# A change to a kernel

A Trainium2 kernel in Tile. Each change is traced through the code before it is run; then its result is given, and at the end why.

## The inputs

From the reference program:

~~~python
D_MODEL = 1024
BATCH = 1
SEQ = 2048
DEPTH = 2
N_META = 16
BLOCK = 128
N_PAD = BLOCK - N_META
NORM_EPS = 1e-6
NEG = -1e30
SB_HEADS = 8
SB_DIM = 64
SB_WIDTH = SB_HEADS * SB_DIM
MLA_HEADS = 8
MLA_Q_LORA = 256
MLA_KV_LORA = 128
MLA_NOPE = 64
MLA_ROPE = 32
MLA_V = 64
MLA_WIDTH = MLA_HEADS * MLA_V
ROPE_BASE = 10000.0
SWA_HEADS = 16
SWA_KV_HEADS = 2
SWA_DIM = 64
SWA_WINDOW = 128
SWA_WIDTH = SWA_HEADS * SWA_DIM
EVEN_SPLITS = [SB_WIDTH, SB_WIDTH, SB_WIDTH, SB_WIDTH,
               MLA_Q_LORA, MLA_KV_LORA, MLA_ROPE, MLA_WIDTH]
EVEN_IN = sum(EVEN_SPLITS)
EVEN_OUT = SB_WIDTH + MLA_WIDTH
ODD_SPLITS = [SWA_WIDTH, SWA_KV_HEADS * SWA_DIM, SWA_KV_HEADS * SWA_DIM, SWA_WIDTH]
ODD_IN = sum(ODD_SPLITS)
ODD_OUT = SWA_WIDTH
kernel_name = "hybrid_stickbreak_mla_swa_meta"
_drawn_inputs = setup_inputs
def setup_inputs(seed: int = 0) -> dict:
    key = jax.random.key(seed)
    ks = jax.random.split(key, 13)
    ne = (DEPTH + 1) // 2
    no = DEPTH // 2
    f32 = jnp.float32
    def w(k, shape, fan_in):
        return jax.random.normal(k, shape, f32) * (fan_in ** -0.5)
    def gain(k, shape):
        return 1.0 + 0.05 * jax.random.normal(k, shape, f32)
    return {
        "x": jax.random.normal(ks[0], (BATCH, SEQ, D_MODEL), f32),
        "meta": jax.random.normal(ks[1], (N_META, D_MODEL), f32),
        "norm_g": gain(ks[2], (DEPTH, D_MODEL)),
        "final_g": gain(ks[3], (D_MODEL,)),
        "ev_w_in": w(ks[4], (ne, D_MODEL, EVEN_IN), D_MODEL),
        "ev_q_norm_g": gain(ks[5], (ne, MLA_Q_LORA)),
        "ev_kv_norm_g": gain(ks[6], (ne, MLA_KV_LORA)),
        "ev_w_uq": w(ks[7], (ne, MLA_Q_LORA, MLA_HEADS * (MLA_NOPE + MLA_ROPE)), MLA_Q_LORA),
        "ev_w_ukv": w(ks[8], (ne, MLA_KV_LORA, MLA_HEADS * (MLA_NOPE + MLA_V)), MLA_KV_LORA),
        "ev_w_out": w(ks[9], (ne, EVEN_OUT, D_MODEL), EVEN_OUT),
        "od_w_in": w(ks[10], (no, D_MODEL, ODD_IN), D_MODEL),
        "od_sinks": 0.5 * jax.random.normal(ks[11], (no, SWA_HEADS), f32),
        "od_w_out": w(ks[12], (no, ODD_OUT, D_MODEL), ODD_OUT),
    }
def setup_inputs(seed=0):
    import zlib
    import numpy as np
    out = dict(_drawn_inputs(seed))
    spreads = {}
    factors = {'meta': 2.861, 'ev_q_norm_g': 8.0, 'ev_kv_norm_g': 8.0, 'od_sinks': 11.127}
    for name, (base, spread) in spreads.items():
        noise = np.random.default_rng([zlib.crc32(name.encode()), seed]).standard_normal(out[name].shape)
        drawn = base * np.exp(spread * noise) if base else spread * noise
        out[name] = __import__('jax').numpy.asarray(drawn.astype(out[name].dtype))
    for name, factor in factors.items():
        out[name] = (out[name] * factor).astype(out[name].dtype)
    return out
~~~

## The kernel

This version passes the check below. Parts that the changes do not touch are left out, as marked.

~~~python
import heapq
from contextlib import ExitStack
import numpy as np
import concourse.bass as bass
import concourse.tile as tile
from concourse import mybir
F32 = mybir.dt.float32
F32R = mybir.dt.float32r
AF = mybir.ActivationFunctionType
ALU = mybir.AluOpType
AX = mybir.AxisListType
PSUM = bass.MemoryType.PSUM
# ... lines 13 to 18 left out
PAD = 10
BK = 122
BC = BK + 1
NB = 17
NT = BK * NB
assert PAD + NMETA + SEQ == NT
# ... lines 25 to 27 left out
EV = [512, 512, 512, 512, 256, 128, 32, 512]
EO = [0] + list(np.cumsum(EV))
OH, OD_ = 16, 64
QB = 108
NQB = 19
WIN = 252
EPS = 1e-6
NEG = -1e30
CW = 32.0
MOFF = 384.0
QG = [(0, 1), (1, 5), (5, 9), (9, 13), (13, 17)]
DG = [(0, 4), (4, 8), (8, 11), (11, 14), (14, 17)]
GW = 4 * BK
def constants():
    f = np.float32
    c = {}
# ... lines 44 to 55 stand in the diff
    te[1:BC, 1:] = -(i[:, None] >= i[None, :]).astype(f)
    c["tri"] = te
    ms = np.zeros((P, BK), f)
    ms[1:BC] = np.where(i[:, None] < i[None, :], 0, NEG)
    c["ms"] = ms
    c["mk"], c["mk0"] = mk, mk0
    names = list(c)
    pack = np.concatenate([c[n] for n in names], axis=1)
    off, o = {}, 0
    for n in names:
        off[n] = (o, o + c[n].shape[1])
        o += c[n].shape[1]
    crow = np.zeros((5, 4, NT), f)
    crow[0, 0::2] = 1
    crow[1, 0::2] = -MOFF
    crow[1, 0::2, :PAD] = -2.0 ** 99
    crow[4, 0::2] = 1
    half = ROPE // 2
    inv = np.power(f(10000.0), -np.arange(half, dtype=f) / f(half)).astype(f)
    pos = np.maximum(np.arange(NT) - PAD, 0).astype(f)
    ang = pos[None, :] * inv[:, None]
    cos, sin = (x.astype(f) for x in (np.cos(ang), np.sin(ang)))
    ropek = np.concatenate([cos, cos, -sin, sin], 0)
    ropeq = np.tile(np.stack([cos, sin], 1), (MH, 1, 1))
    slopes = np.power(f(2.0), f(-8.0) * (np.arange(OH, dtype=f) + f(1)) / f(OH)).astype(f)
    bias = np.zeros((3, QB, WIN), f)
    q = np.arange(QB)[:, None]
    w = np.arange(WIN)[None, :]
    srel = w - NMETA - 128
    d = (q - srel).astype(f)
    for v, lo in enumerate((0, -QB, -100000)):
        ok = (d >= 0) & (d < 128) & (srel >= lo) & (w >= NMETA)
        bias[v] = np.where(ok, -d, NEG)
        bias[v, :, :NMETA] = -(q + NMETA - np.arange(NMETA)[None, :]).astype(f)
    slo = np.zeros((P, 8 + 2 * OH), f)
# ... lines 91 to 94 left out
    return dict(crow=crow, pack=pack, off=off, ropek=ropek, ropeq=ropeq, bias=bias, slo=slo, slopes=slopes)
# ... lines 96 to 106 left out
def attention_plan():
    ops = []
    def buf(ring):
        b = Buf()
        b.ring, b.users = ring, 0
        return b
    def op(kind, s, m, eng, cost, deps, acq=(), rel=(), alt=None, late=()):
        o = Op()
        o.kind, o.s, o.m, o.eng, o.cost, o.alt = kind, s, m, eng, cost, alt
        o.deps = [(d, HEAD.get((d.kind, kind), 0)) for d in deps if d is not None] + [(d, DMA_NS) for d in late]
        o.acq, o.rel, o.outs = acq, [], []
        for b in rel:
            use(o, b)
        ops.append(o)
        return o
    def use(o, b):
# ... lines 123 to 131 stand in the diff
        return n / 1.2 + 85
    def gps(n):
        return n * 2.1 + 190
    groups = [(p, g) for p in range(NPAIR) for g in (4, 3, 2, 1, 0)]
    qk_s = qk_m = None
    q_ends, done, gdone, i = [], {}, [], 0
    for gi, (p, g) in enumerate(groups):
        G = Group()
        G.p, G.g, G.i = p, g, gi
        G.b0, G.b1 = QG[g]
        G.n = (G.b1 - G.b0) * BK
        G.acc = [None, None]
# ... lines 144 to 150 stand in the diff
            s.first, s.last = t == 0, t == G.b1 - 1
            s.bs, s.bm = G.b1 - 1 - t, t
            s.js, s.jm = max(s.bs - G.b0, 0) * BK, max(s.bm - G.b0, 0) * BK
            s.ns, s.nm = G.n - s.js, G.n - s.jm
            s.zp, s.sp, s.h, s.l, s.a, s.ms, s.pt = ([None, None] for _ in range(7))
            late_s, late_m = ([x] if s.first and x else [] for x in gate)
            if p and g == 4:
                for late, b in ((late_s, s.bs), (late_m, s.bm)):
                    late += next(done[p - 1, x] for x in RELOAD if group_of(b) in RELOAD[x])
# ... lines 160 to 167 stand in the diff
                o = op("lo", s, m, "Pool", gps(s.ns), [o], [b_l], [b_sp], alt=("DVE", 2.2 * dve(s.ns)))
                o = tri[m] = op("tri", s, m, "PE", pe(2, s.ns), [o], rel=[b_h, b_l])
# ... lines 170 to 184 stand in the diff
                    acc[m], b_acc[m] = x, b_p
                else:
                    o = op("acc", s, m, "Pool", gps(s.nm), [x, acc[m]], rel=[b_p], alt=("DVE", 2.2 * dve(s.nm)))
                    acc[m] = o
                    if t == 1:
# ... lines 190 to 200 stand in the diff
                done[p, g].append(op("rm", s, 0, "Pool", gps(G.n), [o, og], rel=[b_og, b_rd]))
                gdone.append(done[p, g])
            prev = s
            i += 1
        q_ends.append((qk_s, qk_m))
    for o in ops:
        for d, w in o.deps:
            d.outs.append((o, w))
    return ops
# ... lines 210 to 218 stand in the diff
       ("Pool", "ACT"): 80}
def list_schedule(ops, rank=RANK, move=MOVE, rings=RINGS):
    engines = ("PE", "ACT", "DVE", "Pool")
    held = {r: [] for r in rings}
    users, wait, rt, pri = {}, {}, {}, {}
    ready = {e: [] for e in engines}
    for i, o in enumerate(ops):
        wait[o], rt[o] = len(o.deps), 0
        pri[o] = (o.s.i + rank[o.kind] + rank["head"] * o.m, i)
        for b in o.rel:
            users[b] = b.users
        if not o.deps:
            ready[o.eng].append(o)
    busy = {e: 0 for e in engines}
    out, events, tick, now = [], [], 0, 0
    while len(out) < len(ops):
        again = True
        while again:
            again = False
            for e in engines:
# ... lines 239 to 241 left out
                for src in engines:
                    for o in ready[src]:
                        own = src == e
                        if rt[o] > now or not own and (not o.alt or o.alt[0] != e or busy[src] - now < move[o.kind]):
# ... lines 246 to 248 left out
                        k = (pri[o][0] + (0 if own else rank["other"]), pri[o][1])
                        if best is None or k < best[0]:
                            best = (k, o, src)
                if best:
                    _, o, src = best
                    ready[src].remove(o)
# ... lines 255 to 257 left out
                    busy[e] = now + (o.cost if src == e else o.alt[1])
# ... lines 259 to 264 left out
        while True:
            now, _, what, x = heapq.heappop(events)
# ... lines 267 to 284 left out
def build(tc, a, off, upto=99):
    nc = tc.nc
    V, S, G, T = nc.vector, nc.scalar, nc.gpsimd, nc.tensor
# ... lines 288 to 300 left out
    def pool(st, name, bufs, space=None, right=False):
        kw = dict(reuse_waits="tile") if space != DRAM else {}
# ... lines 303 to 313 left out
    d_sk = [dt_(f"d_sk{p}", [64, 4, NB * BC], F32R) for p in range(NPAIR)]
# ... lines 315 to 317 left out
    d_v = dt_("d_v", [BC, NB, 512])
    d_mv = dt_("d_mv", [BK, NB, 512])
    d_sg = [dt_(f"d_sg{p}", [P, NT]) for p in range(8)]
    d_og = [dt_(f"d_og{g}", [P, 8, (b1 - b0) * BK]) for g, (b0, b1) in enumerate(QG)]
# ... lines 322 to 329 left out
    ident = cst.tile([P, P], F32, name="ident")
# ... lines 331 to 339 left out
    def split(hi, lo, src, heng=None, leng=None):
        (heng or V).tensor_copy(hi, src)
        (leng or G).tensor_tensor(lo, src, f(hi), op=ALU.subtract)
# ... lines 343 to 345 left out
    def dense(ps, wh, wl, xh, xl, c0, c1, m0, m1, hook=None):
        k_n = wh.shape[1]
        o = ps[:m1 - m0, :c1 - c0]
        for k in range(k_n):
            T.matmul(o, wh[:, k, m0:m1], xh[:, k, c0:c1], start=(k == 0), stop=False)
            T.matmul(o, wh[:, k, m0:m1], xl[:, k, c0:c1], start=False, stop=False)
            T.matmul(o, wl[:, k, m0:m1], xh[:, k, c0:c1], start=False, stop=(k == k_n - 1))
# ... lines 353 to 355 left out
    def dense_tm(ps, xh, xl, r0, r1, wh, wl, c0, c1):
        k_n = wh.shape[1]
        o = ps[:r1 - r0, :c1 - c0]
        for k in range(k_n):
            T.matmul(o, xh[:, k, r0:r1], wh[:, k, c0:c1], start=(k == 0), stop=False)
            T.matmul(o, xh[:, k, r0:r1], wl[:, k, c0:c1], start=False, stop=False)
            T.matmul(o, xl[:, k, r0:r1], wh[:, k, c0:c1], start=False, stop=(k == k_n - 1))
        return o
    def silu(pool_, ps, n):
        g = pool_.tile([P, 512], F32, tag="sl", name="sl", bufs=2)[:, :n]
        V.tensor_scalar(g, ps, -1.0, 88.0, op0=ALU.mult, op1=ALU.min)
# ... lines 367 to 369 left out
        V.tensor_tensor(g, ps, g, op=ALU.mult)
        return g
    def load_w(wp, rp, src, c0, n, g, segs=None, eng=None):
        raw = rp.tile([P, KT, P], F32, tag="raw", name="raw")[:, :, :n]
        for (s0, s1, o0) in (segs or [(c0, c0 + n, 0)]):
            dma(raw[:, :, o0:o0 + s1 - s0], src[:, s0:s1].rearrange("(k p) c -> p k c", p=P))
        if g is not None:
            (eng or G).tensor_tensor(raw, raw, g.unsqueeze(2).to_broadcast([P, KT, n]), op=ALU.mult)
        wh = wp.tile([P, KT, P], F32R, tag="wh", name="wh")[:, :, :n]
        wl = wp.tile([P, KT, P], F32R, tag="wl", name="wl")[:, :, :n]
        split(wh, wl, raw)
        return wh, wl
    b2 = ExitStack()
    MSC = float((NOPE + ROPE) ** -0.5)
    plan = list_schedule(attention_plan())
    groups = sorted({o.s.G.i: o.s.G for o in plan}.values(), key=lambda g: g.i)
    slots = dict(big=0, small=0)
    KS = {}
    p0, p1 = off["tri"][0], off["mk0"][1]
    def open_b2():
        nonlocal qps, kp0, cp, rnd
        qps = [pool(b2, "qp0", 1), None]
        cp_ = pool(b2, "cp", 1)
# ... lines 393 to 400 stand in the diff
            alloc_k(0, g, "early")
        load_qs(groups[0])
        load_k(0, 4, mla=False)
        load_qm(groups[0])
        load_k(0, 0, sb=False)
        load_mk(0, 1)
    qps = kp0 = kps = cp = None
    rnd = {}
    def C(n):
        return cp[:, off[n][0] - p0:off[n][1] - p0]
    def early(p, g, x):
        return p == 0 and (x in (0, 2) if g == 4 else x in (1, 3) if g == 0 else x == 1 and g == 1)
    def alloc_k(p, g, when="all"):
        nb = QG[g][1] - QG[g][0]
        w, size = ("small", 2) if g == 0 else ("big", 5)
# ... lines 416 to 419 left out
        for x, (t, sh, dt) in enumerate((("k", [P, 4, nb * BC], F32R), ("mk", [98, 4, nb * BK], F32R),
# ... lines 421 to 425 left out
    def load_mk(p, g):
        c0, c1 = QG[g][0] * BK, QG[g][1] * BK
        mk = KS[p, g][2]
        for m in range(2):
            dma(mk[0:64, 2 * m:2 * m + 2], d_mk[:, NPAIR * m + p, :, c0:c1])
        dma(mk[64:98], d_kr[:, :, c0:c1])
    def load_mv(p, g):
        dma(KS[p, g][4][:BK], d_mv[:, QG[g][0]:QG[g][1], p * P:(p + 1) * P])
    def load_k(p, g, sb=True, mla=True):
        c0, c1 = QG[g][0] * BK, QG[g][1] * BK
        _, k, mk, v, mv = KS[p, g]
        if sb:
            for j in range(2):
                dma(k[64 * j:64 * j + 64], d_sk[p][:, :, QG[g][0] * BC:QG[g][1] * BC])
# ... lines 440 to 442 left out
        if sb:
            dma(v[:BC], d_v[:, QG[g][0]:QG[g][1], p * P:(p + 1) * P])
    def load_qs(G):
        c0, n = G.b0 * BK, G.n
        G.q = qps[G.i % 2].tile([P, 2, GW], F32R, tag="q", name="q")
        dma(G.q[:, :, :n], d_sq[G.p][:, :, c0:c0 + n])
    def load_qm(G):
        c0, n = G.b0 * BK, G.n
        G.mq = qps[G.i % 2].tile([98, 4, GW], F32R, tag="mq", name="mq")
# ... lines 452 to 455 left out
    with ExitStack() as st:
# ... lines 457 to 461 left out
        ust.enter_context(tc.manual_schedule(engines={E_.PE, E_.Activation, E_.DVE, E_.Pool, E_.SP}))
# ... lines 463 to 473 left out
        with ExitStack() as st2:
# ... lines 475 to 481 left out
            def load_x0(b):
                xt = xts[b] = tmp.tile([P, D], F32, tag="xt", name="xt", bufs=3)
                if b == 0:
                    V.memset(xt[0:32], 0.0)
                    dma(xt[32:BK], a["x"][0, 32 - PAD - NMETA:BK - PAD - NMETA])
                    dma(xt[PAD + NMETA:32], a["x"][0, 0:32 - PAD - NMETA])
                    dma(xt[PAD:PAD + NMETA], a["meta"])
                else:
                    r = b * BK - PAD - NMETA
                    dma(xt[:BK], a["x"][0, r:r + BK])
            def scale0(b):
# ... lines 493 to 497 left out
                V.tensor_scalar(xt[:BK], xt[:BK], sq[:BK], None, op0=ALU.mult)
            def trans0(b):
                tps[b] = [ps_t.tile([P, 512], F32, tag="nt", name="nt") for _ in range(2)]
                xt = xts.pop(b)
                for k in range(KT):
                    T.transpose(tps[b][k // 4][:, (k % 4) * BK:(k % 4 + 1) * BK], xt[:BK, k * P:(k + 1) * P],
                                ident[:BK, :BK])
            def evac0(b):
                tp, c = tps.pop(b), slice(b * BK, (b + 1) * BK)
                for j in range(2):
# ... lines 508 to 512 left out
                    for i, k in enumerate(k4):
                        V.scalar_tensor_tensor(xl[:, k, c], o[i], g[i], f(xh[:, k, c]), op0=ALU.mult, op1=ALU.subtract)
# ... lines 515 to 535 left out
            dma(ident, a["pack"][:, off["ident"][0]:off["ident"][1]])
# ... lines 537 to 540 left out
            for t, src in ((gT[1], a["norm_g"][1]), (qng, a["ev_q_norm_g"][0]), (kng, a["ev_kv_norm_g"][0])):
                dma(t, src.rearrange("(k p) -> p k", p=P))
            warm = ps_v.tile([P, 512], F32, tag="v", name="warm")
            for i in range(14):
                T.matmul(warm[:, :P], ones, ones, start=(i == 0), stop=(i == 13))
# ... lines 546 to 590 left out
        def col0(i):
            kind, p = COLS[i]
            return dict(q=EO[0], k=EO[1], g=EO[3], m=EO[7])[kind] + p * P
        def col_w(i):
            return load_w(wp, rp, win, col0(i), P, None)
        def col_unit(i, w, b0, b1, tmp, hook=None, stg=None):
            kind, p = COLS[i]
            c0, c1 = b0 * BK, b1 * BK
# ... lines 599 to 606 left out
            if kind == "k":
                u = t[:, :, :(b1 - b0) * BC].rearrange("p s (b c) -> p s b c", c=BC)
                G.memset(f(u[:, :, :, 0:1]), 0.0)
                hi, lo = (u[:, i, :, 1:] for i in range(2))
                o = o.rearrange("p (b c) -> p b c", c=BK)
            else:
                hi, lo = (t[:, i, :n] for i in range(2))
            S.activation(hi, o, AF.Copy, scale=x)
            V.scalar_tensor_tensor(lo, o, x, f(hi), op0=ALU.mult, op1=ALU.subtract)
# ... lines 616 to 619 left out
            else:
                for m in range(2):
                    dma(d_sk[p][:, 2 * m:2 * m + 2, b0 * BC:b1 * BC], t[64 * m:64 * m + 64, :, :(b1 - b0) * BC])
        with ExitStack() as st2:
# ... lines 624 to 629 left out
            def rope_evac(x1, x2, c1, c2, op, n, t, t12=(("rt1", tmp, 1), ("rt2", tmp, 1))):
                m = x1.shape[0]
                t1, t2 = (y.tile([P, 512], F32, tag=x, name=x, bufs=z)[:m, :n] for x, y, z in t12)
                V.tensor_tensor(t1, x1, c1, op=ALU.mult)
                V.tensor_tensor(t2, x2, c2, op=ALU.mult)
                V.tensor_tensor(t1, t1, t2, op=op)
                split(t[:m, 0, :n], t[:m, 1, :n], t1)
            def latent(ws, c0, n, before=None, between=None):
                nk = len(ws)
                cf, sq = [], []
                for j in range(nk):
# ... lines 641 to 648 left out
                    (V if j else G).tensor_tensor(q[:, :n], c[:, :n], c[:, :n], op=ALU.mult)
                    cf.append(c)
                    sq.append(q)
                if nk == 2:
                    V.tensor_tensor(sq[0][:, :n], sq[0][:, :n], sq[1][:, :n], op=ALU.add)
                return cf, sq[0]
            def latent_norm(cp_, cf, sq, gs, n):
                nk = len(cf)
                ss = ps_x.tile([P, 512], F32, tag="x", name="pss")
                T.matmul(ss[:, :n], ones, sq[:, :n], start=True, stop=True)
# ... lines 659 to 663 left out
                for j in range(nk):
                    V.scalar_tensor_tensor(cf[j][:, :n], cf[j][:, :n], gs[:, j:j + 1], r[:, :n],
                                           op0=ALU.mult, op1=ALU.mult)
                    split(ch[:, j, :n], cl[:, j, :n], cf[j][:, :n], leng=(V, G)[j])
                return ch, cl
            def kr_unit(w, c0, n):
                ps = ps_x.tile([P, 512], F32, tag="x", name="pskr")
                for k in range(KT):
                    both = (ps[:, :n], w[:, k], xh[:, k, c0:c0 + n])
                    high = (ps[0:64, :n], w[:, k, 0:64], xl[:, k, c0:c0 + n])
                    for i, x in enumerate((both, high) if k == 0 else (high, both)):
                        T.matmul(*x, start=(k == 0 and i == 0), stop=(k == KT - 1 and i == 1), skip_group_check=True)
                return ps
            def kr_out(ps, c0, n, tab):
# ... lines 678 to 681 left out
                V.tensor_tensor(t0[0:64, :n], ps[0:64, :n], u[0:64, :n], op=ALU.add)
                rope_evac(t0[0:32, :n], t0[32:64, :n], tab[0:32, 0, :n], tab[32:64, 0, :n], ALU.add, n, t)
                for i in range(2):
                    dma(d_kr[0:32, 2 * i:2 * i + 2, c0:c0 + n], t[:, :, :n])
            def up_nope(w, ch, cl, c0, n, dst):
                dv = dst.rearrange("r (m p) s c -> r m p s c", m=2)
                for pp in range(2):
                    t = stage(n)
                    for i in range(2):
                        p = 2 * pp + i
# ... lines 692 to 694 left out
                    for m in range(2):
                        dma(dv[0:64, m, 2 * pp:2 * pp + 2, :, c0:c0 + n].rearrange("r p s c -> r (p s) c"),
                            t[64 * m:64 * m + 64].rearrange("r p s c -> r (p s) c"))
            def kv_up(c0, n, ch, cl):
                up_nope(wk, ch, cl, c0, n, d_mk)
                b0 = c0 // BK
                nb = n // BK
                for i in range(nb):
# ... lines 703 to 709 left out
                    if i % 2 or i == nb - 1:
                        dma(d_mv[:, b0 + i - i % 2:b0 + i + 1], vt[:BK, :i % 2 + 1])
            def q_up(c0, n, ch, cl):
# ... lines 713 to 718 left out
                for t, (c1, c2, op) in enumerate(((cos, sin, ALU.subtract), (sin, cos, ALU.add))):
# ... lines 720 to 726 left out
            SEG = [(b0 * BK, (b1 - b0) * BK) for b0, b1 in DG]
# ... lines 728 to 732 left out
            prev = None
            for g, (c0, n) in enumerate(SEG):
# ... lines 735 to 746 left out
                if prev:
                    kv_up(*prev)
                prev = (c0, n) + latent_norm(kvp, *lat, kng, n)
# ... lines 750 to 752 left out
            def middle():
                wq[1] = split_w(raw_q, V)
                kv_up(*prev)
# ... lines 756 to 765 left out
            first = []
# ... lines 767 to 774 left out
            for c0, n in SEG[1:]:
                if c0 == SEG[-2][0]:
                    raw_c = raw_w([(col0(0), col0(0) + P, 0)])
                if c0 == SEG[1][0]:
                    l0, n0 = lat, SEG[0][1]
                    lat = latent(wq, c0, n, lambda: first.extend([0, n0, *latent_norm(qp, *l0, qng, n0)]))
                    prev = first
# ... lines 782 to 785 left out
                q_up(*prev)
                prev = (c0, n) + latent_norm(qp, *lat, qng, n)
            for j in range(2):
                col_unit(0, nxt, DG[j][0], DG[j][1], None, None, stage)
            q_up(*prev)
            ust.close()
        with ExitStack() as st2:
# ... lines 793 to 802 left out
            V.tensor_copy(ident_b, ident)
            low = mxp.tile([P, 1], F32, name="low", bufs=1)
            G.memset(low, 2 * NEG)
# ... lines 806 to 808 left out
            msk0 = mxp.tile([P, BK - PAD], F32, name="msk0", bufs=1)
            dma(msk0, a["pack"][:, off["mq0"][0] + PAD:off["mq0"][1]])
            def mla_max():
                row = None
                for p in range(NPAIR):
                    for m in range(2):
# ... lines 815 to 817 left out
                        G.memset(mc, 2 * NEG)
                        for g in (4, 3, 2, 1, 0):
                            b0, b1 = QG[g]
                            n = (b1 - b0) * BK
                            Q = mxp.tile([96, GW], F32R, tag="mxq", name="mxq")
                            dma(Q[:, :n], d_mq[0:96, NPAIR * m + p, 0, b0 * BK:b1 * BK])
                            for b in range(b0, b1):
                                hi_, i = (b + 1) * BK, 0
                                while hi_ > PAD:
                                    lo_ = max(PAD, hi_ - 512)
# ... lines 828 to 830 left out
                                    T.matmul(o, Q[:, (b - b0) * BK:(b - b0 + 1) * BK], K[:, lo_:hi_], start=True, stop=True)
                                    if i == 0:
                                        msk = msk0[:BK] if b == 0 else mskd[:BK, 512 - w:]
                                        V.tensor_tensor_reduce(o, o, msk, 1.0, low[:BK], op0=ALU.add,
# ... lines 835 to 845 left out
                        V.tensor_scalar(mn[:BK], mx[:BK], -1.0, None, op0=ALU.mult)
                        def row(mn=mn, h=NPAIR * m + p):
                            ps = ps_x.tile([P, 512], F32, tag="x", name="psr")
                            T.matmul(ps[:NB, :BK], mn[:BK], ident_b[:BK, :BK], start=True, stop=True)
# ... lines 850 to 863 left out
            for i in range(len(COLS)):
                cur, nxt = nxt, (col_w(i + 1) if i + 1 < len(COLS) else None)
                for j, (b0, b1) in enumerate(DG):
                    if i > 0:
                        col_unit(i, cur, b0, b1, tmp, hook)
                    elif j > 1:
                        col_unit(i, cur, b0, b1, tmp)
            assert credit[0] < -1e6
    if upto < 2:
        b2.close()
        es.close()
        return dict(d_sq=d_sq, d_sk=d_sk, d_mq=d_mq, d_mk=d_mk, d_v=d_v, d_mv=d_mv, d_sg=d_sg)
    with b2:
# ... lines 877 to 882 left out
        ps_a = pool(b2, "psa", 1, PSUM)
        def load_sg(G):
            c0, n = G.b0 * BK, G.n
            G.sg = sgp.tile([P, 2, GW], F32, tag="sg", name="sg")
            for i in range(2):
                dma(G.sg[:, i, :n], d_sg[4 * i + G.p][:, c0:c0 + n])
        def work(tag, bufs, dt=F32):
            return tp.tile([P, GW], dt, tag=tag, name=tag, bufs=bufs)
        def loc(b):
            kg = group_of(b)
            return kg, b - QG[kg][0]
        def qks(s, m):
            kg, bi = loc(s.bs)
            k = KS[s.G.p, kg][1]
            c = slice(bi * BC, (bi + 1) * BC)
# ... lines 898 to 908 stand in the diff
        def carry(s, m):
            n, k = s.ns, s.prev.ns
            V.tensor_scalar(s.sp[m][0:1, n - k:n], s.prev.zp[m][0:1, :k], -1.0 / CW, None, op0=ALU.mult)
        def high(s, m, on):
            n, sp = s.ns, s.sp[m]
            h = s.h[m] = work(f"h{m}", 2, F32R)
            if on == "ACT":
                S.activation(h[:BC, :n], sp[:BC, :n], AF.Copy)
            else:
                V.tensor_copy(h[:BC, :n], sp[:BC, :n])
        def low(s, m, on):
            n = s.ns
            l = s.l[m] = work(f"l{m}", 2, F32R)
            on_(on).tensor_tensor(l[:BC, :n], s.sp[m][:BC, :n], f(s.h[m][:BC, :n]), op=ALU.subtract)
        def tri(s, m):
            n, z = s.ns, s.zp[m]
            T.matmul(z[:BC, :n], rnd["tri"][:BC], s.h[m][:BC, :n], start=False, stop=False, skip_group_check=True)
            T.matmul(z[:BC, :n], rnd["tri"][:BC], s.l[m][:BC, :n], start=False, stop=True, skip_group_check=True)
# ... lines 927 to 933 stand in the diff
            v = KS[s.G.p, kg][3]
            for m in range(2):
                T.matmul(s.G.av[64 * m:64 * m + 64, s.js:s.G.n], v[:BC, bi, 64 * m:64 * m + 64], s.a[m][:BC, :s.ns],
                         start=s.first, stop=s.last, skip_group_check=True)
        def put(g):
            return S if g.i + 2 >= len(groups) else nc.sync
        def ogs(s, m):
            n = s.G.n
            og = work("og", 2)
            V.tensor_tensor(og[:, :n], s.G.av[:, :n], s.G.sg[:, 0, :n], op=ALU.mult)
            put(s.G).dma_start(d_og[s.G.g][:, s.G.p], og[:, :n])
        def qkm(s, m):
            kg, bi = loc(s.bm)
            k = KS[s.G.p, kg][2]
            c = slice(bi * BK, (bi + 1) * BK)
            q = s.G.mq[:, :, s.jm:s.G.n]
            ms = s.ms[m] = ps_m.tile([P, 512], F32, tag="ms", name="ms")
# ... lines 951 to 964 stand in the diff
                prev, g.acc[m] = g.acc[m], work(f"acc{m}", 3)
# ... lines 966 to 972 stand in the diff
            v = KS[s.G.p, kg][4]
            for m in range(2):
                T.matmul(s.G.mav[64 * m:64 * m + 64, s.jm:s.G.n], v[:BK, bi, 64 * m:64 * m + 64], s.pt[m][:BK, :s.nm],
                         start=s.first, stop=s.last)
        def ogm(s, m):
            n = s.G.n
            og = s.G.og = work("og", 2)
            V.tensor_tensor(og[:, :n], s.G.mav[:, :n], s.G.sg[:, 1, :n], op=ALU.mult)
        def den(s, m):
            g = s.G
            dn = g.dn = ps_m.tile([P, 512], F32, tag="ms", name="dn")
            for i in range(2):
                T.matmul(dn[64 * i:64 * i + 64, :g.n], ones[:BK, :64], g.acc[i][:BK, :g.n], start=True, stop=True)
        def rden(s, m):
            g, n = s.G, s.G.n
            r = g.r = work("rd", 1)
            S.activation(r[:, :n], g.dn[:, :n], AF.Copy)
        def recip(s, m):
            r = s.G.r[:, m * BK:(m + 1) * BK]
            V.reciprocal(r, r)
        def rmul(s, m):
# ... lines 994 to 1001 stand in the diff
        load_mv(0, 1)
        load_k(0, 3, mla=False)
        load_k(0, 2)
        load_k(0, 1, mla=False)
        load_k(0, 3, sb=False)
        load_k(0, 0, mla=False)
        load_k(0, 4, sb=False)
        load_qs(groups[1])
        load_qm(groups[1])
        load_sg(groups[0])
        load_sg(groups[1])
        with tc.manual_schedule(engines={E_.PE, E_.Activation, E_.DVE, E_.Pool}):
            for o in plan:
                RUN[o.kind](o.s, o.m, *([o.on] if o.alt else []))
                g = o.s.G
                nxt = groups[g.i + 2] if g.i + 2 < len(groups) else None
                if nxt and o.s.last and o.m == 1 and o.kind in ("qks", "qkm"):
                    (load_qs if o.kind == "qks" else load_qm)(nxt)
                if o.kind not in ("ogs", "rm"):
# ... lines 1021 to 1030 left out
    if upto < 3:
        es.close()
        return dict(d_og=d_og)
# ... lines 1034 to 1042 left out
    cst_, pst_, wst, vst, mst = (ExitStack() for _ in range(5))
    mst.enter_context(tc.manual_schedule(engines={E_.PE, E_.Activation, E_.DVE, E_.Pool, E_.SP}))
# ... lines 1045 to 1051 left out
    def load_x(b):
        xt = xts[b] = tmp.tile([P, D], F32, tag="xt", name="xt")
        if b == 0:
            G.memset(xt[0:32], 0.0)
            dma(xt[PAD:PAD + NMETA], a["meta"])
            dma(xt[PAD + NMETA:BK], a["x"][0, 0:BK - PAD - NMETA])
        else:
            r = b * BK - PAD - NMETA
# ... lines 1060 to 1076 left out
        G.tensor_tensor(l, raw, f(h), op=ALU.subtract)
    def out_mm(b, j, k):
        h, l, o = part(b * BK)
        r, ps = slice(b * BK - o, (b + 1) * BK - o), pss[b][:, j]
        T.matmul(ps[:BK], h[:, k, r], wo[j][k][0], start=(k == 0), stop=False)
        T.matmul(ps[:BK], h[:, k, r], wo[j][k][1], start=False, stop=False)
        T.matmul(ps[:BK], l[:, k, r], wo[j][k][0], start=False, stop=(k == KT - 1))
# ... lines 1084 to 1088 left out
    def add(b):
        xt, ps = xts[b], pss[b]
        for j in range(2):
            V.tensor_tensor(xt[:BK, 512 * j:512 * (j + 1)], ps[:BK, j], xt[:BK, 512 * j:512 * (j + 1)], op=ALU.add)
# ... lines 1093 to 1097 left out
    def turn(b):
        xt = xts.pop(b)
        tp = nts[b] = ps_t.tile([P, 2, 512], F32, tag="nt", name="nt")
        for k in range(KT):
            T.transpose(tp[:, k // 4, (k % 4) * BK:(k % 4 + 1) * BK], xt[:BK, k * P:(k + 1) * P], ident[:BK, :BK])
    def place(b, rows=None):
# ... lines 1104 to 1106 left out
        T.matmul(ps[:, :BK], rss.pop(b)[:BK].to_broadcast([BK, P]), ident[:BK, :BK], start=True, stop=True)
        rs = tmp1.tile([P, BK], F32, tag="rs", name="rs", bufs=1)
        V.tensor_copy(rs, ps[:, :BK])
        src = [tp[:, j, :4 * BK].rearrange("p (k c) -> p k c", k=4) for j in range(2)]
        for j in range(2):
            V.tensor_tensor(src[j], src[j], rs.unsqueeze(1).to_broadcast([P, 4, BK]), op=ALU.mult)
            S.activation(h[:, 4 * j:4 * j + 4, c], src[j], AF.Copy)
        for j in range(2):
            V.tensor_tensor(l[:, 4 * j:4 * j + 4, c], src[j], f(h[:, 4 * j:4 * j + 4, c]), op=ALU.subtract)
    first = [QG[4][0] + i for i in range(3)]
    fourth = first[-1] + 1
# ... lines 1118 to 1128 left out
    for b in first:
        pss[b] = ps_v.tile([P, 2, 512], F32, tag="o", name="pso")
    for k in range(KT):
# ... lines 1132 to 1136 left out
        else:
            loaded.append(pieces.pop(0))
            load_og(*loaded[-1])
            load_x(first[k + 2 - KT])
        for b in first:
# ... lines 1142 to 1144 left out
    b4, b0 = seq[-2:]
    slots = [(b, j) for b in seq[:-2] for j in range(2)] + [(b4, 0), (b0, 0), (b4, 1), (b0, 1)]
    loads, adds, moves = first[2:] + seq, list(first), []
    when = {first[0]: -2, first[1]: -2}
    for t, (b, j) in enumerate(slots):
        step()
        new = []
        while adds and when.get(adds[0], t) < t - (1 < t < 4) and adds[0] not in (b4, b0):
            new.append(adds.pop(0))
            add(new[-1])
        if t == 0:
            pss[first[0]] = pss[first[1]]
# ... lines 1157 to 1159 left out
        if t == 0:
            turn(first[0])
# ... lines 1162 to 1182 left out
    R0 = PAD + NMETA
# ... lines 1184 to 1206 left out
    def w1_part(w, k):
        g = gT[1][:, k:k + 1]
        S.activation(w[0][:, k], w[2][:, k], AF.Copy, scale=g)
        V.scalar_tensor_tensor(w[1][:, k], w[2][:, k], g, f(w[0][:, k]), op0=ALU.mult, op1=ALU.subtract)
# ... lines 1211 to 1247 left out
    with ExitStack() as st2:
        w = w1_load([(1024, 1024 + P, 0)])
        for b in (b4, b0):
            add(b)
# ... lines 1252 to 1264 left out
        V.tensor_tensor(sinks, sink, slo[:, 8 + OH:], op=ALU.mult)
        TM = [(PAD, TA[0][1])] + TA[1:]
        for x, (c0, c1) in enumerate(TB[::-1] + TM[::-1]):
            n = c1 - c0
            if x in (1, 3):
                b = b4 if x == 1 else b0
# ... lines 1271 to 1287 left out
        def v_rows(vT, c0, n):
            pt = ps_t.tile([P, 2, 512], F32, tag="nt", name="nt")[:, 0].rearrange("p (a b) -> p a b", a=4)
# ... lines 1290 to 1293 left out
            for i in range(cnt):
                T.transpose(pt[:m, i], vT[:, i0 + m * i:i0 + m * (i + 1)], ident)
            if i0:
                T.transpose(pt[:i0, 3], vT[:, :i0], ident)
                V.tensor_copy(vt[:i0, 3], pt[:i0, 3])
                dma(d_vm, vt[:i0, 3])
            V.tensor_copy(vt[:m, :cnt], pt[:m, :cnt])
            x0 = c0 + i0 - R0 + P
            dma(d_v1[x0:x0 + n - i0].rearrange("(i p) c -> p i c", p=m), vt[:m, :cnt])
        last = None
        for (c0, c1) in TB + TM:
            n = c1 - c0
            o = dense1(psd(), w, c0, c1)
            if last:
                v_rows(*last)
            vT = tmp.tile([P, 512], F32, tag="vT", name="vT")
            S.activation(vT[:, :n], o, AF.Copy)
            last = (vT, c0, n)
        w = w1(heads(0, 0))
        v_rows(*last)
        cst_.close()
        d_q1v = d_q1.rearrange("(s i) h c -> i h s c", s=2)
        for i in range(8):
# ... lines 1317 to 1320 left out
            for (c0, c1) in TB + TA if i < 7 else TA + TB:
# ... lines 1322 to 1326 left out
                V.scalar_tensor_tensor(t[:, 1, :n], o, slo[:, i:i + 1], f(t[:, 0, :n]), op0=ALU.mult, op1=ALU.subtract)
# ... lines 1328 to 1333 left out
    if upto < 5:
        bst.close()
        es.close()
        return dict(d_q1=d_q1, d_kk=d_kk, d_v1=d_v1)
    with ExitStack() as st2, tc.manual_schedule(engines={E_.PE, E_.Activation, E_.DVE, E_.Pool}):
# ... lines 1339 to 1355 left out
        def scores(u):
# ... lines 1357 to 1361 left out
            den = tmp.tile([P, 4], F32, tag="den", name="den")
            nm = tmp.tile([P, 4], F32, tag="nm", name="nm")
            se = tmp.tile([P, 4], F32, tag="se", name="se")
            if half == 0 and kv == 0 and n > 0:
                V.scalar_tensor_tensor(b.B[:, 0:NMETA], ones[:QB, 0:NMETA], float(-b.t0), mb, op0=ALU.mult, op1=ALU.add)
            outs = []
            for hh in range(4):
# ... lines 1369 to 1373 left out
                T.matmul(o, q, b.kk[:, 2 * kv, :ww], start=(hh % 2 == 0), stop=False, skip_group_check=True)
                T.matmul(o, q, b.kk[:, 2 * kv + 1, :ww], start=False, stop=True, skip_group_check=True)
            for hh in range(4):
                h = h0 + hh
                V.tensor_tensor_reduce(s_sb[:nq, hh, :ww], outs[hh], b.B[:nq, :ww], 1.0, sinks[:nq, h:h + 1],
                                       op0=ALU.add, op1=ALU.max, accum_out=mx[:nq, hh:hh + 1])
            V.tensor_tensor(nm[:nq], mx[:nq], slo[:nq, 8 + h0:12 + h0], op=ALU.mult)
            V.tensor_tensor(se[:nq], sink[:nq, h0:h0 + 4], nm[:nq], op=ALU.add)
            return nm, den, se
        def exps(u, nm, den, se):
            b = blks[u[0]]
            nq, ww, s_sb = b.nq, b.ww, S_[u]
            for hh in range(4):
                h = 8 * u[2] + 4 * u[1] + hh
                S.activation(s_sb[:nq, hh, :ww], s_sb[:nq, hh, :ww], AF.Exp, bias=nm[:nq, hh:hh + 1], scale=SLOPES[h],
                             accum_out=den[:nq, hh:hh + 1])
            S.activation(se[:nq], se[:nq], AF.Exp)
        def scale(u, nm, den, se):
            b = blks[u[0]]
            nq, ww, s_sb = b.nq, b.ww, S_[u]
            V.tensor_tensor(den[:nq], den[:nq], se[:nq], op=ALU.add)
            V.reciprocal(den[:nq], den[:nq])
            G.tensor_tensor(s_sb[:nq, :, :ww], s_sb[:nq, :, :ww],
                            den[:nq].unsqueeze(2).to_broadcast([nq, 4, ww]), op=ALU.mult)
        def trans(u):
# ... lines 1399 to 1401 left out
            for j, (w0, w1_) in enumerate(((0, P), (P, b.ww))):
                tps = ps_t.tile([P, 4, QB], F32, tag="pt", name="pt")
                for hh in range(4):
                    T.transpose(tps[:w1_ - w0, hh, :nq], s_sb[:nq, hh, w0:w1_], ident[:nq, :nq])
                pt = PT[n, half, kv, j] = tmp.tile([P, 4, QB], F32, tag=f"pt{kv}{j}", name="ptsb")
                if j == 0:
                    S.activation(pt[:w1_ - w0, :, :nq], tps[:w1_ - w0, :, :nq], AF.Copy)
                else:
                    V.tensor_copy(pt[:w1_ - w0, :, :nq], tps[:w1_ - w0, :, :nq])
        def attend(n, half):
            b = blks[n]
            nq, nk, t0 = b.nq, b.nk, b.t0
            av = ps_v.tile([P, 4, QB], F32, tag="av", name="av1")
            for j, (v, m) in enumerate(((b.v1, P), (b.v2, nk))):
                for kv in range(2):
                    pt = PT.pop((n, half, kv, j))
                    T.matmul(av[64 * kv:64 * kv + 64, :, :nq], v[:m, 64 * kv:64 * kv + 64], pt[:m, :, :nq],
# ... lines 1419 to 1421 left out
            if c > 0:
                og = tmp.tile([P, 4, QB], F32, tag="og", name="og", bufs=1)
                V.tensor_copy(og[:, :, :c], av[:, :, :c])
                dma(d_o[:, hs, t0:t0 + c], og[:, :, :c])
            if c < nq:
                V.tensor_copy(ogw["last"][:, hs, t0 + c - LAST * P:t0 + nq - LAST * P], av[:, :, c:nq])
        def gates():
            order_ = [(i, A) for A in (True, False) for i in range(8)]
            w = wg
            for y, (i, A) in enumerate(order_):
# ... lines 1432 to 1442 left out
                for x, (c0, c1) in enumerate(groups):
# ... lines 1444 to 1449 left out
                    for k in range(KT):
                        for z, (wt, xt) in enumerate(((w[0], h), (w[0], l), (w[1], h))):
                            T.matmul(ps[:, :n], wt[:, k], xt[:, k, c0 - o:c1 - o], start=(k == 0 and z == 0),
# ... lines 1453 to 1460 left out
        def gate_evac(ps, i, x0, n):
            g1 = tmp.tile([P, 488], F32, tag="sl1", name="sl1", bufs=3)
            def s1():
                V.tensor_scalar(g1[:, :n], ps[:, :n], -1.0, 88.0, op0=ALU.mult, op1=ALU.min)
# ... lines 1465 to 1468 left out
            def s3():
                V.tensor_tensor(g1[:, :n], ps[:, :n], g1[:, :n], op=ALU.mult)
# ... lines 1471 to 1477 left out
        def load_wout(k):
# ... lines 1479 to 1490 left out
            def lo():
                G.tensor_tensor(ol, ogw["raw"], f(oh), op=ALU.subtract)
            return ld, [hi, lo]
        def open_late():
            bst.close()
            lp = ogw["pool"] = pool(st2, "late", 2, right=True)
            ogw["fg"] = lp.tile([P, D], F32, name="fg", bufs=1)
            dma(ogw["fg"], a["final_g"].unsqueeze(0).to_broadcast([P, D]))
            ogw["last"] = lp.tile([P, 8, P], F32, name="last", bufs=1)
            ogw["open"] = True
        def prepare(i):
# ... lines 1502 to 1504 left out
            else:
                lp = ogw["pool"]
                th, tl = [lp.tile([P, 8, P], F32R, tag=t, name=t, bufs=3) for t in ("ogh", "ogl")]
                raw = ogw["last"] if i == LAST else lp.tile([P, 8, P], F32, tag="raw", name="raw")
# ... lines 1509 to 1516 left out
            def mul():
                e.tensor_tensor(raw, raw, gt, op=ALU.mult)
            def hi():
                V.tensor_copy(th, raw)
            def lo():
# ... lines 1522 to 1525 left out
            if i < LAST:
                for x, fn in enumerate((mul, hi, lo, put)):
                    later((2 if i else 4) + x, fn)
            else:
                for fn in (mul, hi, lo, put):
                    fn()
        def project(i, th, tl):
# ... lines 1533 to 1537 left out
            for j in range(2):
# ... lines 1539 to 1543 left out
                for k in range(KT):
                    for x, (l, r) in enumerate(((th, oh), (th, ol), (tl, oh))):
                        T.matmul(ps, l[:, k], r[:, k, c], start=(k == 0 and x == 0), stop=(k == KT - 1 and x == 2))
                        yield 216
                def add(ps=ps, c=c):
                    V.tensor_tensor(xt[:, c], ps, xt[:, c], op=ALU.add)
# ... lines 1550 to 1552 left out
                later(1, add)
            later(2, lambda: (final if i < LAST else final_last)(i, xt))
            state["done"] += 1
        def square(xt, c):
# ... lines 1557 to 1562 left out
            if c.start:
                V.tensor_tensor(ogw["xg"], xt[:, c], ogw["fg"][:, c], op=ALU.mult)
        def final_last(i, xt):
            ss, yt = tmp.tile([P, 1], F32, tag="ss", name="ss"), ogw["yt"]
            V.tensor_tensor(ss, ogw["ss"][:, 0:1], ogw["ss"][:, 1:2], op=ALU.add)
            rstd(ss, P, 1.0 / D)
            V.scalar_tensor_tensor(yt[:, :512], xt[:, :512], ss, ogw["fg"][:, :512], op0=ALU.mult, op1=ALU.mult)
# ... lines 1570 to 1572 left out
        def final(i, xt):
# ... lines 1574 to 1578 left out
            def out():
                V.scalar_tensor_tensor(yt, xt, ss, ogw["fg"], op0=ALU.mult, op1=ALU.mult)
# ... lines 1581 to 1584 left out
        state = dict(open=0, split=0, ready=0, prepared=0, done=0, credit=2500.0, spent=0.0)
        queue = [gates()]
        TOTAL = 8 * 3 * 8 * (SEQ / 2.4 + 15) + (LAST + 1) * 48 * 216
        def fill(limit):
# ... lines 1589 to 1601 left out
            if "open" in ogw:
                top = LAST + 1 if limit else LAST
                while state["prepared"] < min(state["ready"], state["done"] + 3, top) and state["split"] < 2:
# ... lines 1605 to 1629 left out
        while state["done"] <= LAST or due:
# ... lines 1631 to 1654 left out
~~~

## The check

Each version is built for the chip and then run in the instruction-level simulator with its race detector on. The run must end, and the outputs must be finite and agree with the reference within bounds. A version can fail by a data race, a semaphore race, a deadlock, NaN or inf, wrong values, a read of memory that it has not written, or a refusal by the build. The simulator fills memory that was never written with NaN and refuses most reads of bytes that still belong to an earlier tile. Tile gives a tile its slot at its first write; tiles of one tag take their slots in the order in which the code first writes them, while other ready work may be reordered; a deadlock over slots is found when the kernel is built.

## Change 1, to the kernel above

~~~diff
--- before.py
+++ after.py
@@ -44,12 +44,12 @@
     i = np.arange(BK)
     c["ident"] = np.eye(P, dtype=f)
     mk = np.zeros((P, BK), f)
-    mk[:BK] = np.where(i[:, None] > i[None, :], NEG, 0)
+    mk[:BK] = i[:, None] <= i[None, :]
     mk0 = mk.copy()
-    mk0[:, :PAD] = 0
+    mk0[:, :PAD] = 1
     for n, m in (("mq", mk), ("mq0", mk0)):
         c[n] = np.zeros((P, BK), f)
-        c[n][:BK] = m[:BK].T
+        c[n][:BK] = np.where(m[:BK].T > 0, 0, NEG)
     te = np.zeros((P, BC), f)
     te[:BC, 0] = -1
     te[0] = -CW
@@ -123,9 +123,9 @@
         o.rel.append(b)
         b.users += 1
     def pe(passes, n):
-        return passes * (n / 2.24 + 4)
+        return passes * max(n / 2.24 + 6, 107)
     def pair(n):
-        return n / 0.56 + 102
+        return 4 * (n / 2.38 + 2) + 140
     def dve(n):
         return n / 0.96 + 69
     def act(n):
@@ -144,7 +144,7 @@
         gate = q_ends[gi - 2] if gi > 1 else [None, None]
         b_av, b_mav = buf("av"), buf("mav")
         tri, b_tri, acc, b_acc = ([None, None] for _ in range(4))
-        prev = av = mav = None
+        prev = av = None
         for t in range(G.b1):
             s = Step()
             s.G, s.t, s.i, s.prev = G, t, i, prev
@@ -160,8 +160,11 @@
             aa, bz = [], []
             for m in range(2):
                 b_zp, b_a, b_sp, b_h, b_l = (buf(f"{x}{m}") for x in ("zp", "a", "sp", "h", "l"))
-                qk_s = op("qks", s, m, "PE", pe(2, s.ns) + (52 if s.bs >= G.b0 else 0), [qk_s], [b_zp], late=late_s)
-                o = op("e", s, m, "ACT", act(s.ns), [qk_s], [b_sp])
+                qk_s = op("qks", s, m, "PE", pe(2, s.ns), [qk_s], [b_zp], late=late_s)
+                o = qk_s
+                if s.bs >= G.b0:
+                    o = op("z", s, m, "DVE", 270, [o])
+                o = op("e", s, m, "ACT", act(s.ns), [o], [b_sp])
                 if prev:
                     o = op("c", s, m, "DVE", dve(prev.ns) + 60, [o, tri[m]], rel=[b_tri[m]])
                 o = op("h", s, m, "DVE", dve(s.ns) + 200, [o], [b_h], alt=("ACT", act(s.ns)))
@@ -170,15 +173,13 @@
                 b_tri[m] = b_zp
                 aa.append(op("a", s, m, "ACT", act(s.ns), [o], [b_a], [b_zp]))
                 bz.append(b_a)
-            o = av = op("avs", s, 0, "PE", pair(s.ns), aa + [av], [b_av] if s.first else [], bz)
-            if s.last:
-                b_og = buf("og")
-                done[p, g] = [op("ogs", s, 0, "DVE", dve(G.n), [o], [b_og], [b_av, b_og], late=gdone[-2] if gi > 1 else ())]
             pp, bp = [], []
             for m in range(2):
                 b_ms, b_p = buf("ms"), buf(f"acc{m}" if s.first else f"p{m}")
-                qk_m = op("qkm", s, m, "PE", pe(3, s.nm) + (52 if s.bm >= G.b0 else 0), [qk_m], [b_ms], late=late_m)
+                qk_m = op("qkm", s, m, "PE", pe(3, s.nm), [qk_m], [b_ms], late=late_m)
                 x = op("p", s, m, "ACT", act(s.nm), [qk_m], [b_p], [b_ms])
+                if s.bm >= G.b0:
+                    x = op("pm", s, m, "DVE", 270, [x])
                 pp.append(x)
                 bp.append(b_p)
                 if s.first:
@@ -190,11 +191,14 @@
                         use(o, b_acc[m])
                         b_acc[m] = buf(f"acc{m}")
                         o.acq = [b_acc[m]]
-            o = mav = op("avm", s, 0, "PE", pair(s.nm), pp + [mav], [b_mav] if s.first else [], bp)
+            o = av = op("av", s, 0, "PE", pair(s.ns) + pair(s.nm) + 180, aa + pp + [av], [b_av, b_mav] if s.first else [],
+                        bz + bp)
             if s.last:
+                b_og = buf("og")
+                done[p, g] = [op("ogs", s, 0, "DVE", dve(G.n), [o], [b_og], [b_av, b_og], late=gdone[-2] if gi > 1 else ())]
                 b_dn, b_og, b_rd = buf("ms"), buf("og"), buf("rd")
                 og = op("ogm", s, 0, "DVE", dve(G.n), [o], [b_og], [b_mav], late=gdone[-2] if gi > 1 else ())
-                o = op("dn", s, 0, "PE", pair(G.n), acc, [b_dn], b_acc)
+                o = op("dn", s, 0, "PE", pair(G.n) + 180, acc, [b_dn], b_acc)
                 o = op("rd", s, 0, "ACT", act(G.n), [o], [b_rd], [b_dn])
                 for m in range(G.b1 - G.b0):
                     o = op("rc", s, m, "DVE", 8 * dve(BK) - 400, [o])
@@ -210,9 +214,9 @@
 DMA_NS = 6000
 RINGS = dict(zp0=2, zp1=2, a0=2, a1=2, sp0=2, sp1=2, h0=2, h1=2, l0=2, l1=2, av=1, mav=1, ms=2,
              p0=2, p1=2, acc0=3, acc1=3, og=2, rd=1)
-RANK = dict(qks=-8.69, e=-1.0, rc=5.0, c=0.83, h=6.8, lo=-5.92, tri=-1.18, a=3.58, avs=1.76, ogs=-0.44, qkm=-1.61, p=3.19, acc=8.47, avm=1.59, ogm=7.44, dn=1.64, rd=-5.97, rm=-9.39, head=0.74, other=-3.4)
-MOVE = dict(lo=922, acc=1386, h=1245)
-HEAD = {("lo", "tri"): -200, ("a", "avs"): -40, ("p", "avm"): -40}
+RANK = dict(qks=-5.12, z=3.0, e=6.78, rc=-14.5, c=-8.79, h=30.95, lo=-11.62, tri=-1.69, a=7.61, av=4.0, ogs=13.94, qkm=-3.42, p=5.87, pm=3.0, acc=-21.83, ogm=15.74, dn=1.3, rd=-0.65, rm=-0.05, head=1.03, other=-4.61)
+MOVE = dict(lo=685, acc=2297, h=121)
+HEAD = {("lo", "tri"): -200, ("a", "av"): -40, ("p", "av"): -40}
 LAT = {("PE", "PE"): 0, ("PE", "ACT"): 200, ("PE", "DVE"): 200, ("PE", "Pool"): 250, ("ACT", "ACT"): 95,
        ("ACT", "PE"): 250, ("ACT", "DVE"): 200, ("ACT", "Pool"): 195, ("DVE", "DVE"): 60, ("DVE", "PE"): 320,
        ("DVE", "ACT"): 180, ("DVE", "Pool"): 230, ("Pool", "Pool"): 60, ("Pool", "PE"): 80, ("Pool", "DVE"): 80,
@@ -393,8 +397,8 @@
         kp0 = pool(b2, "kp0", 1)
         cp = cp_.tile([P, p1 - p0], F32, name="cp")
         dma(cp, a["pack"][:, p0:p1])
-        for n in ("ident", "tri", "ms", "mk", "mk0"):
-            src = ident if n == "ident" else C(n)
+        for n in ("tri",):
+            src = C(n)
             rnd[n] = cp_.tile([P, src.shape[1]], F32R, name=n + "_r")
             V.tensor_copy(rnd[n], src)
         for g in (4, 3, 2, 1, 0):
@@ -898,11 +902,12 @@
             q = s.G.q[:, m, s.js:s.G.n]
             zp = s.zp[m] = ps_z.tile([P, 512], F32, tag=f"z{m}", name=f"zp{m}")
             T.matmul(zp[:BC, :s.ns], k[:, 2 * m, c], q, start=True, stop=False)
-            T.matmul(zp[:BC, :s.ns], k[:, 2 * m + 1, c], q, start=False, stop=(s.bs < s.G.b0))
-            if s.bs >= s.G.b0:
-                T.matmul(zp[:BC, :BK], rnd["ident"][:BC, :BC], rnd["ms"][:BC], start=False, stop=True)
+            T.matmul(zp[:BC, :s.ns], k[:, 2 * m + 1, c], q, start=False, stop=True)
         def on_(e):
             return V if e == "DVE" else G
+        def zmask(s, m):
+            z = s.zp[m][:BC, :BK]
+            V.tensor_tensor(z, z, C("ms")[:BC], op=ALU.add)
         def soft(s, m):
             sp = s.sp[m] = work(f"sp{m}", 2)
             S.activation(sp[:BC, :s.ns], s.zp[m][:BC, :s.ns], AF.Exp); S.activation(sp[:BC, :s.ns], sp[:BC, :s.ns], AF.Ln, bias=1.0)
@@ -927,7 +932,10 @@
         def aexp(s, m):
             x = s.a[m] = work(f"a{m}", 2)
             S.activation(x[:BC, :s.ns], s.zp[m][:BC, :s.ns], AF.Exp)
-        def avs(s, _):
+        def values(s, _):
+            avs(s)
+            avm(s)
+        def avs(s):
             if s.first:
                 s.G.av = ps_a.tile([P, 512], F32, tag="av", name="av")
             kg, bi = loc(s.bs)
@@ -951,14 +959,15 @@
             o = ms[:BK, :s.nm]
             T.matmul(o, k[0:98, 2 * m, c], q[0:98, 2 * m], start=True, stop=False)
             T.matmul(o, k[0:96, 2 * m + 1, c], q[0:96, 2 * m], start=False, stop=False)
-            T.matmul(o, k[0:96, 2 * m, c], q[0:96, 2 * m + 1], start=False, stop=(s.bm < s.G.b0))
-            if s.bm >= s.G.b0:
-                T.matmul(ms[:BK, :BK], rnd["ident"][:BK, :BK], rnd["mk0" if s.bm == 0 else "mk"][:BK], start=False, stop=True)
+            T.matmul(o, k[0:96, 2 * m, c], q[0:96, 2 * m + 1], start=False, stop=True)
         def pexp(s, m):
             pt = s.pt[m] = work(f"acc{m}", 3) if s.first else work(f"p{m}", 2)
             S.activation(pt[:BK, :s.nm], s.ms[m][:BK, :s.nm], AF.Exp, scale=MSC)
             if s.first:
                 s.G.acc[m] = pt
+        def pmask(s, m):
+            x = s.pt[m][:BK, :BK]
+            V.tensor_tensor(x, x, C("mk0" if s.bm == 0 else "mk")[:BK], op=ALU.mult)
         def accum(s, m, on):
             n, g, eng = s.nm, s.G, on_(on)
             if s.t == 1:
@@ -966,7 +975,7 @@
                 eng.tensor_tensor(g.acc[m][:BK, :n], prev[:BK, :n], s.pt[m][:BK, :n], op=ALU.add)
             else:
                 eng.tensor_tensor(g.acc[m][:BK, s.jm:g.n], g.acc[m][:BK, s.jm:g.n], s.pt[m][:BK, :n], op=ALU.add)
-        def avm(s, _):
+        def avm(s):
             if s.first:
                 s.G.mav = ps_a.tile([P, 512], F32, tag="mav", name="mav")
             kg, bi = loc(s.bm)
@@ -994,8 +1003,8 @@
             g, n = s.G, s.G.n
             G.tensor_tensor(g.og[:, :n], g.og[:, :n], g.r[:, :n], op=ALU.mult)
             put(g).dma_start(d_og[g.g][:, 4 + g.p], g.og[:, :n])
-        RUN = dict(qks=qks, e=soft, c=carry, h=high, lo=low, tri=tri, a=aexp, avs=avs, ogs=ogs,
-                   qkm=qkm, p=pexp, acc=accum, avm=avm, ogm=ogm, dn=den, rd=rden, rc=recip, rm=rmul)
+        RUN = dict(qks=qks, z=zmask, e=soft, c=carry, h=high, lo=low, tri=tri, a=aexp, av=values, ogs=ogs,
+                   qkm=qkm, p=pexp, pm=pmask, acc=accum, ogm=ogm, dn=den, rd=rden, rc=recip, rm=rmul)
         left = [2] * len(groups)
         for g in (4, 3, 2, 1, 0):
             alloc_k(0, g, "late")
~~~

### Trace

1. Hunks in order.
 - Constants: `mk`/`mk0` become 1/0 masks. `mq`/`mq0` are derived from them with NEG.
 - Planner costs, and `prev = av = None`.
 - Planner ops: new `z` (DVE) between `qks` and `e`; new `pm` (DVE) after `p`; `avs` and `avm` merge into `av`, which acquires both `b_av` and `b_mav`.
 - RANK and HEAD get the new kinds; MOVE gets only new numbers.
 - `rnd` keeps only `tri`.
 - `qks` and `qkm` lose the identity-times-mask matmul; `zmask` adds `ms` in PSUM; `pmask` multiplies the SBUF tile `pt` by `mk`/`mk0`.
 - RUN names the new functions.

2. Constants. Old `mk[key, query]` was NEG where key > query; the new one is 1 where key <= query. `mk0` has ones in the first 10 query columns, as the old one had zeros there. `np.where(m[:BK].T > 0, 0, NEG)` rebuilds the old `mq` and `mq0` exactly. In block 0 `mla_max` reads `msk0` from `mq0`, so for the real queries there the row maximum still runs over causal keys only. Sizes do not change, so neither do the offsets.

3. Names. The `cp` tile spans `tri` to `mk0`; the printed insertion order is ident, mq, mq0, tri, ms, mk, mk0, so `C("ms")`, `C("mk")` and `C("mk0")` all lie in it, loaded by `dma(cp, ...)`. Remaining reads of `rnd` in the printed lines use only "tri". The old `mav` local has no printed reader left, and `avs(s)`/`avm(s)` are called with one argument, matching their new definitions.

4. `zmask` legality. `V.tensor_tensor(z, z, C("ms")[:BC], op=ALU.add)` has one PSUM input, one SBUF input, an fp32 PSUM output, 123 partitions from 0 and 122 columns. The Trainium skill allows at most one PSUM tensor input per VectorE instruction, and this has one. Row 0 of `ms` is zero, so the carry row is untouched.

5. Does `tri` still accumulate? `qks` writes with start=True and then start=False, setting the written bits; VectorE writes leave those bits alone (PSUM page), so `tri` with start=False adds onto the masked data. The mask covers columns 0:122, the diagonal part, because `s.js` starts there. `e` depends on `z`, and `tri` comes later through `h` and `lo`. Masked entries hold about -1e30, `Exp` gives 0, `Ln` of 1 gives 0, and the later `aexp` gives 0. This half is sound.

6. Order and rings. Every op waits on earlier list ops: `acc` and `av` take `x`, now the `pm` op, when there is one. `p` still releases `ms`, which `pm` does not touch. `av` acquires `b_av, b_mav` on the first step and releases `bz + bp`; `ogs` and `ogm` release the two banks. For t=0, group 4, the SB block is 16 and the MLA block is 0, whose diagonal is not in this group: `z` runs and `pm` does not. At t=13, bm=13 gives jm=0, nm=488, and `pm` masks columns 0:122; at t=16, jm=366 and nm=122. Indices agree with `pmask`. Tile supplies the semaphores for the new accesses. Parts of the slot logic in `list_schedule` are left out; the printed lines show no cycle.

7. `pmask` values. `pexp` now computes `Exp(MSC * ms)` on unmasked diagonal scores, and future keys are zeroed afterwards by multiplication. Formerly they reached `Exp` at about -1e30 and gave 0. Question: can `Exp` overflow to inf for a future key, making inf * 0 = NaN?

8. The exponent. Key rows from `crow` carry 1 and `-MOFF`, and the printed pieces (`mn` is minus `mx`, rows 96 and 97 of the 98-row operand) point to MSC * (s - causal max - 384). MSC is 96^-0.5 = 0.102, so the offset gives 39.2. fp32 exp overflows above 88.7; a future key overflows when its scaled score exceeds the causal maximum by about 128.

9. How large are scores? `ev_q_norm_g` and `ev_kv_norm_g` are multiplied by 8. A normalised latent has unit RMS; with gain 8 and weights scaled by fan_in^-0.5, the q and k nope elements have deviation about 8. A 64-term dot has deviation sqrt(64) * 64 = 512. The rope part, with a k of about 1, adds about 45 in quadrature. Scaled by 0.102 this is about 52.

10. First trip: group 0, block 0, query 10, the first real token. Pad keys carry -2^99, so its causal set is one key; `mla_max` starts its keys at PAD, so its maximum is that single score, spread 52 around zero. The 111 future keys in the block have a maximum near 2.5 * 52.4 = 131. The excess is about 131 with deviation near 57, against a threshold of 128: roughly an even chance per head. Eight heads and the next several queries, with two, three or four causal keys, make at least one overflow very likely. A middle block, with hundreds of causal keys, needs a score near 5 deviations, much rarer. The last query of a block has no future key in it.

11. Does a line close it? `MOFF` gives only the 39 counted; the pad rows affect pad keys alone. Lines 835 to 845 and 850 to 863, which finish `mx` and place the row, are left out, so an extra margin there cannot be excluded. The causal `msk0` indicates that `mx` ignores future keys.

12. Consequence. inf * 0 in `pmask` is NaN in `pt` at a (future key, early query) entry. `acc` and the `avm` matmul sum over keys, so the query's numerator and denominator become NaN, and the NaN travels through `rmul` and `d_og` to the output.

13. Weighing. Planner, names, PSUM mask and slots hold up on the printed lines. The post-exp mask on MLA is the one exposed place: with these inputs overflow in block 0 is expected on any schedule, so the forecast is NaN. The reservation is the left-out end of `mla_max` and the existing `MOFF`, which looks like headroom for such a mask.

Verdict before the run: it produces NaN or inf (chance of passing: 24 in 100).

### Result

The version produced NaN or inf.

~~~text
NonfiniteError: dt.float32@ms_9050_set:[[512, 122], [1, 122]]_acted has 4 nonfinite elements, 0.026874496103198062%
~~~

## Trying a fix

Steps 7 to 10 and 12 found it: `pexp` overflows before `pmask` can multiply. The message names `ms` after the activation; 4 at 0.026874...% means 14884 elements, 122 by 122. The mask must act before `Exp`, in PSUM, as `zmask` does.

~~~diff
--- before.py
+++ after.py
@@ -45,10 +45,10 @@
     c["ident"] = np.eye(P, dtype=f)
     mk = np.zeros((P, BK), f)
-    mk[:BK] = i[:, None] <= i[None, :]
+    mk[:BK] = np.where(i[:, None] > i[None, :], NEG, 0)
     mk0 = mk.copy()
-    mk0[:, :PAD] = 1
+    mk0[:, :PAD] = 0
     for n, m in (("mq", mk), ("mq0", mk0)):
         c[n] = np.zeros((P, BK), f)
-        c[n][:BK] = np.where(m[:BK].T > 0, 0, NEG)
+        c[n][:BK] = m[:BK].T
     te = np.zeros((P, BC), f)
     te[:BC, 0] = -1
@@ -178,7 +178,8 @@
                 b_ms, b_p = buf("ms"), buf(f"acc{m}" if s.first else f"p{m}")
                 qk_m = op("qkm", s, m, "PE", pe(3, s.nm), [qk_m], [b_ms], late=late_m)
-                x = op("p", s, m, "ACT", act(s.nm), [qk_m], [b_p], [b_ms])
+                x = qk_m
                 if s.bm >= G.b0:
                     x = op("pm", s, m, "DVE", 270, [x])
+                x = op("p", s, m, "ACT", act(s.nm), [x], [b_p], [b_ms])
                 pp.append(x)
                 bp.append(b_p)
@@ -967,6 +968,6 @@
                 s.G.acc[m] = pt
         def pmask(s, m):
-            x = s.pt[m][:BK, :BK]
-            V.tensor_tensor(x, x, C("mk0" if s.bm == 0 else "mk")[:BK], op=ALU.mult)
+            x = s.ms[m][:BK, :BK]
+            V.tensor_tensor(x, x, C("mk0" if s.bm == 0 else "mk")[:BK], op=ALU.add)
         def accum(s, m, on):
             n, g, eng = s.nm, s.G, on_(on)
~~~

Future keys now reach `Exp` near -1e30 and become 0, as before the change, with the mask still on VectorE. The `ms` slot stays held from `qkm` through `pm` to `p`, so no new tile is needed. The new risk is a different plan: `pm` now lengthens the hold on the two `ms` slots, and part of the scheduler is left out. The sequence matches `qks`, `z`, `e`, so a pass is likely. Chance of passing: 88 in 100.

The patched version passed the check.

The run confirms that the additive masks, `pm` before `p` and the write into `ms` work together; no hunk ran alone, and the patched version was not run on a chip. It cures the fault: masked scores are bounded before `Exp`. Given up are the 1/0 masks and the multiply after `Exp`; masking stays on VectorE. "The mask must act before `Exp`" is too strong: capping the scores there would also keep `pmask`'s product finite.

## Why change 1 failed

The rule comes from the message: the simulator rejects a nonfinite result of an activation. Before the change, the matmul with `rnd["ident"]` and the NEG `mk` (in block 0, `mk0`) drove future keys to about -1e30 ahead of `Exp`. Harm on a chip is unclear: inf × 0 would be NaN, but the Trainium skill (ScalarE: Activation LUTs) gives +Inf for an infinite exp input and speaks of clamping out-of-range inputs, so a finite overflow's result is open.

The trace in hindsight. The forecast was right, by the real cause. Steps 7 to 10 decided it: unmasked future keys, causal maximum, gains of 8. Recounted: 384 × 0.102 = 39.2; 88.7 + 39.2 = 127.9; 64 × 8 = 512, about 514 with the rope part's 45, scaled 52. Step 12's NaN in `pmask` was not reached: the run stopped at the nonfinite result of `Exp`, ahead of the multiply. The sign and place of the offset in step 8, and step 11's margin, rested on left-out lines; the overflow settles that no sufficient margin exists. That block 0 is the tile stays likely only. The patched version's pass bears the cause out.

To carry over. When a mask added before an exponential becomes a multiplication after it, check whether the subtracted maximum covers the masked entries too; if it is taken over allowed entries only, bound how far the largest masked score can rise above that maximum, with the test's own input scales.
